# A change to a kernel

A Trainium2 kernel in Tile. Each change is traced through the code before it is run; then its result is given, and at the end why.

## The inputs

From the reference program:

~~~python
D_MODEL = 1024
BATCH = 1
SEQ = 512
DEPTH = 1
N_MIXERS = 2
RMS_EPS = 1e-6
MLA_HEADS = 8
QK_NOPE_DIM = 128
QK_ROPE_DIM = 64
V_HEAD_DIM = 128
Q_LORA_RANK = 384
KV_LORA_RANK = 256
ROPE_THETA = 10000.0
Q_BLOCK = 128
MLA_WIDTH = MLA_HEADS * V_HEAD_DIM
MLA_QK_DIM = QK_NOPE_DIM + QK_ROPE_DIM
MLA_IN_WIDTH = Q_LORA_RANK + KV_LORA_RANK + QK_ROPE_DIM + MLA_WIDTH
HYENA_WIDTH = D_MODEL
HYENA_ORDER = 2
SHORT_CONV = 3
POS_EMB_DIM = 33
POS_BANDS = (POS_EMB_DIM - 1) // 2
FILTER_HIDDEN = 64
N_DIRS = 2
DECAY_TARGET = 1e-2
FAST_DECAY_PCT = 0.3
SLOW_DECAY_PCT = 1.5
MIN_DECAY = math.log(DECAY_TARGET) / SLOW_DECAY_PCT
MAX_DECAY = math.log(DECAY_TARGET) / FAST_DECAY_PCT
FILTER_OUT_GAIN = 0.05
HYENA_IN_WIDTH = (HYENA_ORDER + 1) * HYENA_WIDTH + HYENA_WIDTH
GLA_HEADS = 4
GLA_DK = D_MODEL // 2
GLA_DV = D_MODEL
GLA_GATE_RANK = 16
GLA_TAU = 16.0
GLA_CHUNK = 64
DSA_HEADS = 8
DSA_HEAD_DIM = 128
DSA_LATENT = 256
IDX_HEADS = 8
IDX_DIM = 64
DSA_TOPK = 256
def setup_inputs(seed=0):
    out = dict(first_inputs(seed))
    for name, value in second_inputs(seed + 1).items():
        if name != "x":
            out[name + "_2"] = value
    return out
def setup_inputs(seed=0):
    import zlib
    import numpy as np
    out = dict(_drawn_inputs(seed))
    spreads = {}
    factors = {'l0_norm': 8.0,
     'l0_q_norm': 8.0,
     'l0_kv_norm': 8.0,
     'final_norm': 10.643,
     'gla_w_gate_up_2': 3.104,
     'gla_b_gate_2': 8.0,
     'gla_norm_g_2': 19.182,
     'dsa_kv_norm_g_2': 4.52,
     'norm2_g_2': 8.96}
    for name, (base, spread) in spreads.items():
        noise = np.random.default_rng([zlib.crc32(name.encode()), seed]).standard_normal(out[name].shape)
        drawn = base * np.exp(spread * noise) if base else spread * noise
        out[name] = __import__('jax').numpy.asarray(drawn.astype(out[name].dtype))
    for name, factor in factors.items():
        out[name] = (out[name] * factor).astype(out[name].dtype)
    return out
~~~

## The kernel

This version passes the check below. Parts that the changes do not touch are left out, as marked.

~~~python
import math
from contextlib import ExitStack
import numpy as np
import concourse.bass as bass
import concourse.tile as tile
from concourse import mybir
F32 = mybir.dt.float32
F32R = mybir.dt.float32r
I32 = mybir.dt.int32
U32 = mybir.dt.uint32
AF = mybir.ActivationFunctionType
OP = mybir.AluOpType
AX = mybir.AxisListType
PSUM = bass.MemoryType.PSUM
S = 512
D = 1024
KD = D // 128
EPS = 1e-6
NEG = -3.0e38
MARK = -3.4e38
BIG = -1.0e30
TD = 384
NE = 16384
NA = 28
# ... lines 25 to 30 stand in the diff
VEC = {}
_n = 0
for _name, _w in (("l0_norm", 8), ("q_norm", 3), ("kv_norm", 2), ("final_norm", 8), ("norm1", 8),
                  ("dsa_kv", 2), ("gla_norm", 8), ("norm2", 8), ("b_gate", 4), ("b_ada", 48)):
    VEC[_name] = _n
    _n += _w
NVEC = _n
class Build:
    def __init__(self, tc, ins, out, dbg=None, upto=9):
        self.tc, self.nc, self.i, self.out = tc, tc.nc, ins, out
        self.dbg = dbg or {}
        self.upto = upto
        self.late, self.after = [], []
    def t(self, pool, shape, tag, dt=F32, bufs=None, name=None):
        kw = {} if bufs is None else {"bufs": bufs}
        return pool.tile(list(shape), dt, name=name or tag, tag=tag, **kw)
    def bank(self, name="bank"):
        return self.ps.tile([128, 512], F32, name=name, tag="bank")
    def s2(self, dt=F32, shape=(128, 512), name="s2"):
        return self.sb.tile(list(shape), dt, name=name, tag="s2", bufs=8)
    def col(self, shape=(128, 1), dt=F32):
        return self.cp.tile(list(shape), dt, name="col", tag="col", bufs=24)
    def two_halves(self, name):
        t = [self.xp.tile([128, 2, 8, 256], F32R, name=f"{name}{n}", tag="X") for n in range(2)]
# ... lines 55 to 58 left out
    def split(self, hi, lo, src, pool=False):
        nc = self.nc
        nc.scalar.activation(hi, src, AF.Copy)
        e = nc.gpsimd if pool else nc.vector
        e.tensor_tensor(lo, src, hi.bitcast(F32), op=OP.subtract)
    def mm3(self, ps, wh, wl, ah, al, first, last):
        mm = self.nc.tensor.matmul
        mm(ps, wh, ah, start=first, stop=False)
        mm(ps, wh, al, start=False, stop=False)
        mm(ps, wl, ah, start=False, stop=last)
    def wraw(self, ap, shape):
        raw = self.ab.tile([128] + list(shape), F32, name="wr", tag="wr", bufs=2)
        self.nc.sync.dma_start(out=raw, in_=ap)
        return raw
    def wload(self, ap, shape, pool=False, raw=None):
        if raw is None:
            raw = self.wraw(ap, shape)
        hi = self.ab.tile([128] + list(shape), F32R, name="wh", tag="wh", bufs=3)
        lo = self.ab.tile([128] + list(shape), F32R, name="wl", tag="wl", bufs=3)
        self.split(hi, lo, raw, pool)
        return hi, lo
    def rsqrt(self, ps, scale, eps_col):
        nc = self.nc
        w = ps.shape[1]
        sd = self.s2(name="sd")[:, :w]
        nc.scalar.activation(sd, ps, AF.Sqrt, bias=eps_col, scale=scale)
        r = self.s2(name="rstd")[:, :w]
        nc.vector.reciprocal(r, sd)
        return r
    def square_sum(self, n):
        nc, acc, ps, held = self.nc, [], self.bank(), []
        def product(x, hs, start, stop, to=None):
            to = self.late if to is None else to
            to.append(lambda: nc.tensor.matmul(ps[:, hs], self.ones, x, start=start, stop=stop))
        def add(j, sq, hs=slice(0, 512)):
# ... lines 94 to 106 left out
            elif j == 0:
                acc.append(sq)
            else:
                nc.gpsimd.tensor_tensor(acc[0][:, hs], acc[0][:, hs], sq, op=OP.add)
        return ps, add
    def run_late(self, k):
        if k in (2, 5):
            for _ in range((len(self.late) + 1) // 2 if k == 2 else len(self.late)):
                self.late.pop(0)()
    def proj_halves(self, W, hi, lo, evict):
        halves = [slice(0, 256), slice(256, 512)]
        ws, pss = {}, {}
        steps = [(j, halves) for j in range(5)] + [(j, [hs]) for hs in halves for j in range(5, 8)]
        for j, hss in steps:
            if j not in ws:
                ws[j], pss[j] = self.wload(W[j], [KD, 128], j in (1, 3)), self.bank()
            (wh, wl), ps = ws[j], pss[j]
            for hs in hss:
                hf = hs.start // 256
                for k in range(KD):
                    self.mm3(ps[:, hs], wh[:, k], wl[:, k], hi[hf][:, k], lo[hf][:, k], k == 0, k == KD - 1)
                    if k == 5:
                        self.run_late(k)
            hs = slice(hss[0].start, hss[-1].stop)
            evict(j, hs, ps[:, hs])
    def proj_units(self, W, c0, n, hi, lo, evict, kt=KD, pool=False, raw=None, halves=0):
        ws = [self.wload(W[c0 + j], [kt, 128], pool) for j in range(halves)]
        pss = [self.bank() for _ in ws]
        for hf in range(2):
            hs = slice(256 * hf, 256 * hf + 256)
            for j, ((wh, wl), ps) in enumerate(zip(ws, pss)):
                for k in range(kt):
                    self.mm3(ps[:, hs], wh[:, k], wl[:, k], hi[:, k, hs], lo[:, k, hs], k == 0, k == kt - 1)
                    if not hf:
                        self.run_late(k)
                if hf:
                    evict(j, ps)
                yield
        for j in range(halves, n):
            wh, wl = self.wload(W[c0 + j], [kt, 128], pool and not (raw is not None and j < 2), raw if j == 0 else None)
            ps = self.bank()
            for k in range(kt):
                self.mm3(ps, wh[:, k], wl[:, k], hi[:, k], lo[:, k], k == 0, k == kt - 1)
                self.run_late(k)
                if k == 3:
                    yield
            evict(j, ps)
            yield
    def proj(self, *a, **k):
        for _ in self.proj_units(*a, **k):
            pass
# ... lines 158 to 164 left out
    def run(self):
        tc, nc = self.tc, self.nc
        with ExitStack() as es:
            self.es = es
            es.enter_context(tc.manual_schedule(engines={mybir.EngineType.PE}))
            pool = lambda name, **k: es.enter_context(tc.tile_pool(name=name, reuse_waits="tile", **k))
            self.cp = pool("cp", bufs=1)
            self.xp = pool("xp", bufs=4)
# ... lines 173 to 177 left out
            with tc.tile_pool(name="pa", bufs=1, reuse_waits="tile") as self.pa:
# ... lines 179 to 181 left out
            with tc.tile_pool(name="pb", bufs=1, reuse_waits="tile") as self.pb:
# ... lines 183 to 185 left out
            with tc.tile_pool(name="pc", bufs=1, reuse_waits="tile") as self.pc:
                self.phase_c(x3)
    def big(self, dt=F32, name="X"):
        return self.xp.tile([128, 8, 512], dt, name=name, tag="X")
    def consts(self):
# ... lines 191 to 194 left out
        self.ones = c.tile([128, 128], F32, name="ones")
        nc.vector.memset(self.ones, 1.0)
# ... lines 197 to 202 left out
    def late_consts(self):
# ... lines 204 to 211 left out
        self.ident = self.cp.tile([128, 128], F32, name="ident")
        nc.sync.dma_start(out=self.ident, in_=i["ident"])
# ... lines 214 to 222 left out
    def ada_cols(self, pool, j0, j1):
        nc, i = self.nc, self.i
        with self.tc.high_priority(offset=-600):
            for j in range(j0, j1):
# ... lines 227 to 229 left out
                nc.vector.scalar_tensor_tensor(junk, w, 1.0, self.sc, op0=OP.mult, op1=OP.mult,
                                               accum_out=self.adac(j, self.ada_raw))
    def adac(self, j, t=None, n=1):
        t = t or self.ada
        return t[0][:, j:j + n] if j < 16 else t[1][:, j - 16:j - 16 + n]
    def ada_end(self, part):
        nc = self.nc
        b0 = VEC["b_ada"]
        for n in range(2):
            b = self.vecs[:, b0 + 16 * n:b0 + 16 + 32 * n]
            if n == part:
                nc.vector.tensor_tensor(self.ada[n], self.ada_raw[n], b, op=OP.add)
        if part:
            n2 = self.vecs[:, VEC["norm2"]:VEC["norm2"] + 8]
            self.a2 = self.cp.tile([128, 8], F32, name="a2")
            nc.vector.scalar_tensor_tensor(self.a2, self.adac(32, n=8), 1.0, n2, op0=OP.add, op1=OP.mult)
# ... lines 246 to 249 left out
        nc.vector.scalar_tensor_tensor(self.a1, self.adac(8, n=8), 1.0, n1, op0=OP.add, op1=OP.mult)
        nc.vector.tensor_tensor(self.a1, self.a1, fn, op=OP.mult)
    def phase_a(self):
# ... lines 253 to 259 left out
        s0, add0 = self.square_sum(KD)
        for k in range(KD):
            g = self.vec("l0_norm", k)
            nc.scalar.activation(xh[:, k], xT[:, k], AF.Copy, scale=g)
            nc.vector.scalar_tensor_tensor(xl[:, k], xT[:, k], g, xh[:, k].bitcast(F32),
                                           op0=OP.mult, op1=OP.subtract)
# ... lines 266 to 273 left out
        raw = self.big(name="craw")
        sums, held = {}, []
        def ev_c(j, ps):
            nonlocal r0
            if j == 0 and r0 is None:
                def first():
                    nonlocal r0
                    for f in late0:
                        f()
                    r0 = self.rsqrt(s0, 1.0 / D, self.eps)
                    self.late_consts()
                    ev_c(0, ps)
                self.late += [lambda: None, first]
                return
            nc.vector.tensor_tensor(raw[:, j], ps, r0, op=OP.mult)
            if j < 5:
                sq = self.s2(name="sq")
                nc.scalar.activation(sq, raw[:, j], AF.Square)
                if j in (0, 3):
                    sums[j // 3] = self.square_sum(3 if j == 0 else 2)
                held.append(sq)
# ... lines 295 to 299 left out
        self.proj(i["w_a"], 0, 6, xh, xl, ev_c, pool=POOL_A, raw=w0)
# ... lines 301 to 309 left out
        ch = [cc[:, j] for j in range(5)]
        cl = [cc[:, 5 + j] for j in range(3)] + [c2[:, 0], c2[:, 1]]
        for j in range(5):
            g, r = (self.vec("q_norm", j), rq) if j < 3 else (self.vec("kv_norm", j - 3), rk)
            nc.vector.scalar_tensor_tensor(raw[:, j], raw[:, j], g, r, op0=OP.mult, op1=OP.mult)
            self.split(ch[j], cl[j], raw[:, j])
        kph = self.pa.tile([128, 512], F32R, name="kph", tag="kph", bufs=1)
        kpl = self.pa.tile([128, 512], F32R, name="kpl", tag="kpl", bufs=1)
        self.rope(raw[:, 5], kph, kpl)
# ... lines 319 to 322 left out
        def project(pair):
            wrh, wrl = self.wload(i["w_ur"][pair], [3, 128], True)
            kvh, kvl = self.wload(i["w_ukv"][pair], [2, 512], True)
            pr = self.bank()
            for k in range(3):
                self.mm3(pr, wrh[:, k], wrl[:, k], ch[k], cl[k], k == 0, k == 2)
            t1, t2 = self.s2(name="t1"), self.s2(name="t2")
            for b in range(4):
                nc.scalar.activation(t2[32 * b:32 * b + 32], pr[32 * (b ^ 1):32 * (b ^ 1) + 32], AF.Copy)
            nc.vector.tensor_tensor(t1, pr, self.cos, op=OP.mult)
            nc.vector.tensor_tensor(t2, t2, self.sin, op=OP.mult)
            nc.vector.tensor_tensor(t1, t1, t2, op=OP.add)
            qst = []
            for a in range(2):
                q = self.qk("qst")
                h_ = slice(64 * a, 64 * a + 64)
                l_ = slice(64 - 64 * a, 128 - 64 * a)
                nc.scalar.activation(q[h_], t1[h_], AF.Copy)
                nc.vector.tensor_tensor(q[l_], t1[h_], q[h_].bitcast(F32), op=OP.subtract)
                qst.append(q)
            yield
            vh = self.pa.tile([128, 4, 256], F32R, name="vh", tag="v", bufs=4)
            vl = self.pa.tile([128, 4, 256], F32R, name="vl", tag="v", bufs=4)
            for sj in range(4):
                ps = self.bank()
                sl = slice(128 * sj, 128 * sj + 128)
                for k in range(2):
                    self.mm3(ps[:, :256], ch[3 + k][:, sl], cl[3 + k][:, sl], kvh[:, k, 256:], kvl[:, k, 256:],
                             k == 0, k == 1)
                self.split(vh[:, sj], vl[:, sj], ps[:, :256])
                yield
            wqh, wql = self.wload(i["w_uq"][pair], [3, 256], True)
            for a in range(2):
                cs = slice(128 * a, 128 * a + 128)
                pk = self.bank()
                for k in range(2):
                    self.mm3(pk, kvh[:, k, cs], kvl[:, k, cs], ch[3 + k], cl[3 + k], k == 0, k == 1)
                kh, kl = self.qk("kh"), self.qk("kl")
                self.split(kh, kl, pk)
                yield
                pq = self.bank()
                for k in range(3):
                    self.mm3(pq, wqh[:, k, cs], wql[:, k, cs], ch[k], cl[k], k == 0, k == 2)
                qh, ql = self.qk("qh"), self.qk("ql")
                self.split(qh, ql, pq)
                st[pair, a] = [qh, ql, kh, kl, vh[:, :, cs], vl[:, :, cs], qst[a]]
                yield
        def attend():
            turns, sums = [], []
            for hd in range(8):
                qh, ql, kh, kl, vh, vl, qst = st[hd // 2, hd % 2]
                po = self.bank()
                for half in range(2):
                    ph = self.pa.tile([128, 4, 256], F32R, name="ph", tag="pT", bufs=4)
                    pl = self.pa.tile([128, 4, 256], F32R, name="pl", tag="pT", bufs=4)
                    for u in range(2):
                        ts_ = slice(256 * half + 128 * u, 256 * half + 128 * u + 128)
# ... lines 380 to 410 left out
        for _ in project(0):
            pass
        fl = fill()
        for n, _ in enumerate(attend()):
# ... lines 415 to 417 left out
        (s1, add1), (s2, add2) = self.square_sum(8), self.square_sum(8)
# ... lines 419 to 455 left out
        for hf in range(2):
            self.after.append(lambda hf=hf: store(slice(256 * hf, 256 * hf + 256)))
    def warm(self, ap):
        self.nc.scalar.activation(self.col(), ap, AF.Sqrt, scale=0.0)
    def modulate(self, x, a, s, r, hs):
        nc = self.nc
        def part(k0):
# ... lines 463 to 504 left out
    def phase_b(self):
        nc, i, tc = self.nc, self.i, self.tc
        hh, hl = self.hh, self.hl
        W = i["w_b"]
        pb = self.pb
        Y = lambda name, dt=F32: pb.tile([128, 8, 512], dt, name=name, tag="Y", bufs=2)
        ckv = pb.tile([128, 4, 512], F32R, name="ckv")
        ch, cl = [ckv[:, 0], ckv[:, 1]], [ckv[:, 2], ckv[:, 3]]
# ... lines 513 to 520 left out
        with tc.tile_pool(name="pg", bufs=1, reuse_waits="tile") as pg:
# ... lines 522 to 534 left out
            raw = [g2("raw0"), g2("raw1")]
            def index_scores(st, h):
                for tt in (1, 2, 3):
                    w = 128 * (tt + 1)
                    ps = self.bank()
                    ts_ = slice(128 * tt, 128 * tt + 128)
# ... lines 541 to 578 left out
            for n in (64, 128):
                f = self.s2(name="rsf")
                nc.sync.dma_start(out=f, in_=i[f"rs{n}"])
                rs.append(pg.tile([128, 512], mybir.dt.bfloat16, name=f"rs{n}"))
# ... lines 583 to 613 left out
            for h in range(4):
                bs = [self.bank() for _ in range(4)]
                for kk in range(2):
                    wh, wl = self.wload(i["w_gv"][h, kk], [4, 256])
                    for tt in range(4):
                        ts_ = slice(128 * tt, 128 * tt + 128)
# ... lines 620 to 640 left out
            ready = {}
# ... lines 642 to 661 left out
            def gla(h):
                qd, ki, ke, q2, k2, dec = ready.pop(h)
                p1, p2, p3 = self.bank(), self.bank(), self.bank()
                for n in range(3):
                    ns = slice(128 * n, 128 * n + 128)
# ... lines 667 to 669 left out
                for n in range(4):
                    ns = slice(128 * n, 128 * n + 128)
                    nc.tensor.matmul(p1[:, ns], ki[:, ns], qd[:, ns], start=True, stop=True)
                for n in range(4):
                    ns = slice(128 * n, 128 * n + 128)
# ... lines 675 to 686 left out
                for n in (1, 2):
                    nc.vector.scalar_tensor_tensor(S_[n], S_[n - 1], dec[:, n:n + 1],
                                                   kv[n // 2][:, 256 * (n % 2):256 * (n % 2) + 256],
                                                   op0=OP.mult, op1=OP.add)
                yield
                yield
                po = [self.bank(), self.bank()]
                for vt in range(2):
                    vs = slice(256 * h + 128 * vt, 256 * h + 128 * vt + 128)
                    for n in range(4):
                        ns = slice(128 * n, 128 * n + 128)
                        nc.tensor.matmul(po[vt][:, ns], gv[:, n, vs], a[:, ns], start=True, stop=(n == 0))
                        if n:
                            nc.tensor.matmul(po[vt][:, ns], S_[n - 1][:, 128 * vt:128 * vt + 128], q2[:, ns],
                                             start=False, stop=True)
                sq = [self.s2(name="sq") for _ in range(2)]
                for vt in range(2):
                    nc.scalar.activation(sq[vt], po[vt], AF.Square)
                yield
                ss = self.bank()
                for vt in range(2):
                    nc.tensor.matmul(ss, self.ones, sq[vt], start=(vt == 0), stop=(vt == 1))
                r = self.rsqrt(ss, 1.0 / 256, self.eps)
                for vt in range(2):
# ... lines 711 to 713 left out
                    if j not in silu:
                        next(fl)
                    nc.vector.tensor_tensor(o, o, silu[j], op=OP.mult)
                    self.split(ogh[:, j], ogl[:, j], o)
                yield
            fl = fill()
            decays(0)
            while 3 not in qk:
                next(fl)
            for h in range(4):
                for n, _ in enumerate(gla(h)):
                    if n == 0 and h < 3:
                        while 2 * h + 3 not in qk:
                            next(fl)
                        decays(h + 1)
                    next(fl, None)
                    if n % 2:
                        next(fl, None)
            for _ in fl:
                pass
        for tt in (1, 2, 3):
# ... lines 735 to 738 left out
            nc.vector.tensor_tensor(s[:, w - 128:], s[:, w - 128:], cm, op=OP.add)
            for _ in range(16):
# ... lines 741 to 746 left out
        t1 = Y("t1")
        def ev_b(j, ps):
            nc.scalar.activation(sgb[:, j], ps, AF.Copy)
        with tc.tile_pool(name="pz", bufs=1, reuse_waits="tile") as pz:
            self.ada_start(pz, AF.Sigmoid)
            for j in range(8):
                sg = self.s2(name="sga")
                def ev_z(_, ps):
                    nc.scalar.activation(sg, ps, AF.Sigmoid)
                def ev_a(_, ps):
# ... lines 757 to 762 left out
        odh, odl = self.big(F32R, "odh"), Y("odl", F32R)
        with tc.tile_pool(name="pd", bufs=1, reuse_waits="tile") as pd:
            st = {}
            qkt = lambda name: pd.tile([128, 512], F32R, name=name, tag="qk", bufs=7)
            def project(pair):
                wh, wl = self.wload(i["w_uk"][pair], [2, 512], True)
                vh = pd.tile([128, 4, 256], F32R, name="vh", tag="v", bufs=4)
                vl = pd.tile([128, 4, 256], F32R, name="vl", tag="v", bufs=4)
                for sj in range(4):
                    ps = self.bank()
                    sl = slice(128 * sj, 128 * sj + 128)
                    for k in range(2):
                        self.mm3(ps[:, :256], ch[k][:, sl], cl[k][:, sl], wh[:, k, 256:], wl[:, k, 256:], k == 0, k == 1)
                    self.split(vh[:, sj], vl[:, sj], ps[:, :256])
                    yield
                for a in range(2):
                    cs = slice(128 * a, 128 * a + 128)
                    pk = self.bank()
                    for k in range(2):
                        self.mm3(pk, wh[:, k, cs], wl[:, k, cs], ch[k], cl[k], k == 0, k == 1)
                    kh, kl = qkt("kh"), qkt("kl")
                    self.split(kh, kl, pk)
                    st[pair, a] = [kh, kl, vh[:, :, cs], vl[:, :, cs]]
                    yield
                    def ev_q(_, ps):
                        qh, ql = qkt("qh"), qkt("ql")
                        self.split(qh, ql, ps)
                        st[pair, a] += [qh, ql]
                    yield from self.proj_units(W, 40 + 2 * pair + a, 1, hh, hl, ev_q)
            def attend():
                turns, sums = [], []
                for hd in range(8):
                    while len(st.get((hd // 2, hd % 2), ())) < 6:
                        next(fl)
                    kh, kl, vh, vl, qh, ql = st[hd // 2, hd % 2]
                    po = self.bank()
                    for half in range(2):
                        ns = 2 * half + 2
                        ph = pd.tile([128, ns, 256], F32R, name="ph", tag=f"pT{half}", bufs=2)
                        pl = pd.tile([128, ns, 256], F32R, name="pl", tag=f"pT{half}", bufs=2)
# ... lines 803 to 805 left out
                        for u in range(2):
                            tt = 2 * half + u
                            w = max(256, 128 * (tt + 1))
                            ts_ = slice(128 * tt, 128 * tt + 128)
                            sc = self.bank()
                            self.mm3(sc[:, :w], qh[:, ts_], ql[:, ts_], kh[:, :w], kl[:, :w], True, True)
# ... lines 812 to 814 left out
                            nc.gpsimd.tensor_tensor(bias[:, :w], bias[:, :w], sel[tt][:, :w], op=OP.add)
                            nc.vector.scalar_tensor_tensor(bias[:, :w], sc[:, :w], 128 ** -0.5, bias[:, :w],
                                                           op0=OP.mult, op1=OP.add)
                            p = self.probs(bias, w, 1.0)
                            yield
                            if sums and sums[0][0] <= 4 * hd + tt:
                                sums.pop(0)[1]()
                            turns.append(lambda p=p, w=w, ph=ph, pl=pl, u=u: self.turn(p, w, ph, pl, u))
                            if len(turns) > 2:
                                turns.pop(0)()
                        sums.append((4 * hd + 2 * half + 4, lambda po=po, ph=ph, pl=pl, half=half, hd=hd, vh=vh, vl=vl:
                                     weigh(po, ph, pl, half, hd, vh, vl)))
                yield
                turns[0]()
                sums.pop(0)[1]()
                yield
                turns[1]()
                yield
                sums.pop(0)[1]()
            def weigh(po, ph, pl, half, hd, vh, vl):
                hs = slice(256 * half, 256 * half + 256)
                n = 2 * half + 2
                for sj in range(n):
                    self.mm3(po[:, hs], vh[:, sj], vl[:, sj], ph[:, sj], pl[:, sj], sj == 0, sj == n - 1)
                if half:
                    self.split(odh[:, hd], odl[:, hd], po)
            def fill():
                for pair in range(4):
                    yield from project(pair)
                    if pair:
                        c = sum(ZB[:pair - 1])
                        yield from self.proj_units(W, 32 + c, ZB[pair - 1], hh, hl, lambda j, ps, c=c: ev_b(c + j, ps))
            fl = fill()
            for n, _ in enumerate(attend()):
                for _ in range(int((n + 1) * RT[n >= 24]) - int(n * RT[n >= 24])):
                    next(fl, None)
            for _ in fl:
                pass
# ... lines 853 to 855 left out
        def ev_y(j, ps):
            y = self.s2(name="y")
            nc.vector.tensor_tensor(y, ps, sgb[:, j], op=OP.mult)
            nc.vector.tensor_tensor(y, y, t1[:, j], op=OP.add)
            for hf in range(2):
                self.split(yy[0][hf][:, j], yy[1][hf][:, j], y[:, 256 * hf:256 * hf + 256])
        self.proj(i["w_bb"], 0, 8, odh, odl, ev_y)
        x3 = self.big(name="x3")
        ss, add = self.square_sum(8)
        def ev_3(j, hs, ps):
            n = hs.stop - hs.start
            x = x3[:, j, hs]
            for q in range(0, n, 256):
                qs = slice(q, q + 256)
                xr = self.sb.tile([128, 256], F32, name="xr", tag="xr", bufs=2)
                nc.sync.dma_start(out=xr, in_=self.x2d[:, j, hs.start + q:hs.start + q + 256])
                nc.vector.scalar_tensor_tensor(x[:, qs], ps[:, qs], self.adac(16 + j), xr, op0=OP.mult, op1=OP.add)
# ... lines 873 to 875 left out
            add(j, sq, hs)
            if j == 3:
                self.warm(x[:, :1])
            if j == 7:
                self.late.append(lambda: norm(hs))
        def norm(hs):
            if hs.start == 0:
                self.hh, self.hl = self.big(F32R, "h2h"), self.big(F32R, "h2l")
            self.modulate(x3, self.a2, 24, self.rsqrt(ss[:, hs], 1.0 / D, self.eps), hs)
# ... lines 885 to 887 left out
    def phase_c(self, x3):
        nc, i, tc, pc = self.nc, self.i, self.tc, self.pc
        hh, hl = self.hh, self.hl
        NT = TD // 128
        gd = tc.dram_tile([TD // 32, 128, 128, 32], F32, name="gates_d")
        x3d = tc.dram_tile([4, 128, 1024], F32, name="x3_d")
        sub = pc.tile([128, 2, 128], F32, name="sub")
        nc.sync.dma_start(out=sub, in_=i["subT"])
        iota = pc.tile([128, 128], F32, name="iota")
        nc.sync.dma_start(out=iota, in_=i["iota"])
        idr = pc.tile([128, 128], F32R, name="idr")
        nc.scalar.activation(idr, self.ident, AF.Copy)
        vals = pc.tile([128, 4, 2, 8, 16], F32, name="vals")
        idxs = pc.tile([128, 4, 2, 8, 16], U32, name="idxs")
        coef = pc.tile([128, 128], F32, name="coef")
        sidx = pc.tile([128, 2, 128], I32, name="sidx")
        at = {}
        def a_units(j):
            wh, wl = au.pop(j, None) or self.wload(i["u"][j], [8, 128], early)
            ps = self.bank()
            for k in range(8):
                self.mm3(ps[:, :TD], wh[:, k], wl[:, k], hh[:, k, :TD], hl[:, k, :TD], k == 0, k == 7)
                if k == 2 and early:
                    au[j + 1] = self.wload(i["u"][j + 1], [8, 128], True)
                yield
            if j < 2 * NX and j % 2 == 0:
                a = spare[:, TD * (j // 2):TD * (j // 2) + TD]
            else:
                a = pc.tile([128, TD], F32, name="a", tag="a", bufs=NA + 1)
            nc.scalar.activation(a, ps[:, :TD], AF.Gelu)
            at[j] = a
        with tc.tile_pool(name="p1", bufs=1, reuse_waits="tile") as p1:
            def key_scores(q, h, side, S_):
# ... lines 921 to 924 left out
                nc.scalar.activation(S_[:, :, side], ps.rearrange("p (t n) -> p t n", n=128), AF.Copy)
# ... lines 926 to 928 left out
            def ev_q(j, ps):
# ... lines 930 to 933 left out
                nc.scalar.activation(q, ps, AF.Copy)
                self.late.append(lambda: key_scores(q, h, j % 2, S_[h]))
            self.proj(i["w_q"], 0, 16, hh, hl, ev_q, pool=True, halves=3)
            x3t = [None] * 4
            for tt in range(4):
                t = p1.tile([128, 1024], F32, name="x3t", tag="S_", bufs=3)
                for hf in range(2):
                    ps = self.bank()
                    for k in range(4):
                        nc.tensor.transpose(ps[:, 128 * k:128 * k + 128], x3[:, 4 * hf + k, 128 * tt:128 * tt + 128],
                                            self.ident)
                    nc.scalar.activation(t[:, 512 * hf:512 * hf + 512], ps, AF.Copy)
# ... lines 946 to 948 left out
        pr = self.es.enter_context(tc.tile_pool(name="pr", bufs=1, side="right", reuse_waits="tile"))
        more = pr.tile([128, 4, 1024], F32, name="rows")
        spare = more.rearrange("p n d -> p (n d)")
        early, au = True, {0: self.wload(i["u"][0], [8, 128], True)}
        def ahead():
            for j in range(NE // 128):
                yield from a_units(j)
        al = ahead()
        self.pulled = 0
        def pull(n):
            for _ in range(n):
                next(al, None)
                self.pulled += 1
        with tc.tile_pool(name="p2", bufs=1, reuse_waits="tile") as p2:
            ia, ib, gt = self.choose(0, NT, vals, idxs, p2)
            pull(8 * 27)
            Ts = []
            for tt in range(NT):
                ps = self.bank()
                for n, t in enumerate((ia, ib, gt)):
                    nc.tensor.transpose(ps[:, 128 * n:128 * n + 128], t[:, tt], self.ident)
                T = p2.tile([128, 3, 128], F32, name="T", tag="T", bufs=3)
                nc.scalar.activation(T, ps[:, :384].rearrange("p (n t) -> p n t", t=128), AF.Copy)
                Ts.append(T)
# ... lines 973 to 985 left out
            for c in range(TD // 32):
                gb = self.xp.tile([128, 128, 32], F32, name="gb", tag="X")
                for g in range(8 * c, 8 * c + 8):
                    if g + 1 < TD // 4:
                        oh[g + 1] = one_hots(g + 1)
                    o1, o2 = oh.pop(g)
# ... lines 992 to 996 left out
                    nc.scalar.activation(gb[:, :, gs:gs + 4].rearrange("p j t -> p t j"),
                                         ps.rearrange("p (t j) -> p t j", j=128), AF.Copy)
                nc.scalar.dma_start(out=gd[c], in_=gb)
            spx = self.xp.tile([128, 4, 1024], F32, name="spx", tag="X")
            h2t, ysp, rep, fg = [spx[:, n] for n in range(4)]
            n = TD // 32 - 1
            G = {0: spx[:, 2:].rearrange("p n d -> p (n d)")[:, :4 * TD].rearrange("p (c t) -> p c t", t=128)}
            nc.sync.dma_start(out=G[0][:, :n], in_=gd[:n, :, :4].rearrange("c p j t -> p c (j t)"))
            nc.scalar.activation(G[0][:, n], gb[:, :4].rearrange("p j t -> p (j t)"), AF.Copy)
            pull(8)
        rows = self.xp.tile([128, 4, 1024], F32, name="rows", tag="X")
        slots = [rows[:, n] for n in range(4)]
        for hf in range(2):
            ps = self.bank()
            for k in range(4):
                for n, part in enumerate((hh, hl)):
                    nc.tensor.matmul(ps[:, 128 * k:128 * k + 128], part[:, 4 * hf + k, TD:], idr,
                                     start=(n == 0), stop=(n == 1))
            nc.scalar.activation(h2t[:, 512 * hf:512 * hf + 512], ps, AF.Copy)
        with tc.tile_pool(name="p3", bufs=1, reuse_waits="tile") as p3:
            Y = [self.bank() for _ in range(2 * NT)]
            asp = p3.tile([128, 128], F32, name="asp")
            def gather(e):
                table = i["u_rows"] if e < 128 else i["v"].rearrange("j p d -> (j p) d")
                r = slots.pop(0)
                ix = sidx[:, e // 128, e % 128:e % 128 + 1]
                nc.gpsimd.indirect_dma_start(out=r, out_offset=None, in_=table,
                                             in_offset=bass.IndirectOffsetOnAxis(ap=ix, axis=0))
                return e, r
            def sparse(e, r):
                if e < 128:
                    junk = p3.tile([128, 1024], mybir.dt.bfloat16, name="junk", tag="junk", bufs=1)
                    nc.vector.scalar_tensor_tensor(junk, r, 1.0, h2t, op0=OP.mult, op1=OP.mult,
                                                   accum_out=asp[:, e:e + 1])
                    if e == 127:
                        nc.scalar.activation(asp, asp, AF.Gelu)
                        nc.vector.tensor_tensor(coef, coef, asp, op=OP.mult)
                    return
                e -= 128
                if e == 0:
                    nc.vector.tensor_scalar(ysp, r, coef[:, 0:1], None, op0=OP.mult)
# ... lines 1038 to 1044 stand in the diff
                w = p3.tile([128, TD], F32, name="w", tag="w", bufs=2)
# ... lines 1046 to 1076 stand in the diff
                ia, ib, gt = r
                for n, (x, y) in enumerate(((ia, ib), (ib, ia))):
                    nc.vector.scalar_tensor_tensor(sidx[:, n], x[:, 0], 128.0, y[:, 0], op0=OP.mult, op1=OP.add)
                nc.vector.tensor_copy(coef, gt[:, 0])
            early = False
            NJ = NE // 128
            es, got, ready = 0, [], NJ - self.pulled // 8 + NX
            last = ready + LAG
            ch, first = choosing(), None
            def used(j):
                share = [3 if 2 * NX < k < ready else 1 for k in range(first, last)]
# ... lines 1088 to 1122 stand in the diff
                if j == last:
                    xts = self.xp.tile([128, 4, 1024], F32, name="xts", tag="X")
                    f = i["final_g"]
                    nc.sync.dma_start(out=fg, in_=bass.AP(tensor=f.tensor, offset=f.offset, ap=[[0, 128], [1, 1024]]))
# ... lines 1127 to 1146 stand in the diff
        for n in range(2):
            m = v[:, 8 * n:8 * n + 8]
            nc.vector.max(m, s)
            nc.vector.max_index(ix[:, 8 * n:8 * n + 8], m, s)
            if n == 0:
                nc.vector.match_replace(s, m, s, MARK)
    def choose(self, *a):
        for r in self.choose_units(*a):
            pass
        return r
    def choose_units(self, t0, n, vals, idxs, pool):
        nc = self.nc
        def lt(shape, name, dt=F32, tag=None):
            return pool.tile([128, n] + list(shape), dt, name=name, tag=tag or name, bufs=1)
        flat = lambda t: t.rearrange("p n h k -> p (n h) k")
        m = 8 * n
        v1, v2 = [vals[:, t0:t0 + n, s] for s in (0, 1)]
        k1, k2 = lt([8, 16], "k1"), lt([8, 16], "k2")
        nc.vector.tensor_copy(k1, idxs[:, t0:t0 + n, 0])
        nc.vector.tensor_copy(k2, idxs[:, t0:t0 + n, 1])
        cand = lt([8, 50], "cand")
        best, ci = lt([8, 16], "best"), lt([8, 16], "ci", U32)
        for t in range(n):
            o = 0
            for a0, k, w in PAIRS:
                out = cand[:, t, :, o:o + k * w].rearrange("p h (a b) -> p h a b", b=w)
                nc.vector.tensor_tensor(out, v1[:, t, :, a0:a0 + k].unsqueeze(3).to_broadcast([128, 8, k, w]),
                                        v2[:, t, :, :w].unsqueeze(2).to_broadcast([128, 8, k, w]), op=OP.add)
                o += k * w
# ... lines 1176 to 1188 stand in the diff
        for a0, k, w in PAIRS:
            for _ in range(k):
                starts.append(o)
                o += w
        step = flat(lt([8, 16], "step"))
        nc.vector.tensor_tensor(step[:, :, 1:], k1[:, :, 1:], k1[:, :, :15], op=OP.subtract)
# ... lines 1195 to 1209 stand in the diff
        ia = flat(lt([8, 16], "ia", tag="k1"))
        nc.vector.tensor_copy(ia, ki)
        b = cf
        nc.vector.scalar_tensor_tensor(b, ia, 64.0, x, op0=OP.mult, op1=OP.subtract)
        ib = flat(lt([8, 16], "ib", tag="x"))
        nc.vector.tensor_copy(ib, k2[:, :, 0:1].to_broadcast(full))
        nc.vector.tensor_tensor(step[:, :, 1:], k2[:, :, 1:], k2[:, :, :15], op=OP.subtract)
        for a in range(1, 16):
# ... lines 1218 to 1224 stand in the diff
        nc.vector.reciprocal(sm, sm)
        nc.vector.tensor_tensor(gt, gt, sm.unsqueeze(2).to_broadcast(full), op=OP.mult)
        f = lambda t: t.rearrange("p (n h) k -> p n (h k)", h=8)
        yield f(ia), f(ib), f(gt)
def consts_host():
    inv = (1.0 / (10000.0 ** (np.arange(0, 64, 2, dtype=np.float32) / np.float32(64)))).astype(np.float32)
    ang = np.arange(S, dtype=np.float32)[:, None] * inv[None, :]
    cos, sin = np.cos(ang).T.astype(np.float32), np.sin(ang).T.astype(np.float32)
    c = np.concatenate([cos, cos, cos, cos], 0)
    s = np.concatenate([-sin, sin, -sin, sin], 0)
    p, u = np.arange(128)[:, None], np.arange(128)[None, :]
    r = {"cos": c, "sin": s, "ident": np.eye(128, dtype=np.float32)}
    r["dist"] = (p - np.arange(896)[None, :] + 384).astype(np.float32)
    r["sel0"] = np.where(np.arange(256)[None, :] <= p, 0.0, BIG).astype(np.float32)
    r["cm"] = np.where(u <= p, 0.0, NEG).astype(np.float32)
# ... lines 1240 to 1249 left out
def layout(g):
# ... lines 1251 to 1270 left out
    sp = np.zeros((D, 128), np.float32)
# ... lines 1272 to 1294 left out
def kernel(**inputs):
# ... lines 1296 to 1301 left out
    out = nc.dram_tensor("out_0", (S, D), F32, kind="ExternalOutput").ap()
# ... lines 1303 to 1305 left out
    return r.results[0]["out_0"].reshape(1, S, D)
~~~

## The check

Each version is built for the chip and then run in the instruction-level simulator with its race detector on. The run must end, and the outputs must be finite and agree with the reference within bounds. A version can fail by a data race, a semaphore race, a deadlock, NaN or inf, wrong values, a read of memory that it has not written, or a refusal by the build. The simulator fills memory that was never written with NaN and refuses most reads of bytes that still belong to an earlier tile. Tile gives a tile its slot at its first write; tiles of one tag take their slots in the order in which the code first writes them, while other ready work may be reordered; a deadlock over slots is found when the kernel is built.

## Change 1, to the kernel above

~~~diff
--- before.py
+++ after.py
@@ -25,6 +25,7 @@
 NX = 10
 POOL_U = (3,)
 POOL_A = True
+MERGE = 4
 LAG = 20
 ZB, RT = (0, 1, 7), (1.5, 1.1)
 PAIRS = ((0, 1, 16), (1, 1, 8), (2, 1, 5), (3, 1, 4), (4, 1, 3), (5, 3, 2), (8, 8, 1))
@@ -1038,7 +1039,8 @@
                 else:
                     nc.vector.scalar_tensor_tensor(ysp, r, coef[:, e:e + 1], ysp, op0=OP.mult, op1=OP.add)
             ws = {}
-            def weights(j):
+            def weights(j, between=lambda: None):
+                tail = j >= NJ - MERGE
                 if j % 4 == 1 and j + 3 < NJ:
                     g = G[j // 4 + 1] = p3.tile([128, TD // 32, 128], F32, name="G", tag="G", bufs=2)
                     nc.sync.dma_start(out=g, in_=gd[:, :, j + 3:j + 7].rearrange("c p j t -> p c (j t)"))
@@ -1046,31 +1048,46 @@
                 c = lambda t: t.rearrange("p (c t) -> p c t", t=32)
                 nc.vector.tensor_tensor(c(w), c(at.pop(j)), G[j // 4][:, :, 32 * (j % 4):32 * (j % 4) + 32],
                                         op=OP.mult)
-                wh = p3.tile([128, TD], F32R, name="wwh", tag="wwh", bufs=2)
-                wl = p3.tile([128, TD], F32R, name="wwl", tag="wwl", bufs=2)
-                self.split(wh, wl, w)
+                if tail:
+                    wh, wl = [pc.tile([128, TD], F32R, name=n, tag="a", bufs=NA + 1) for n in ("wwh", "wwl")]
+                else:
+                    wh = p3.tile([128, TD], F32R, name="wwh", tag="wwh", bufs=2)
+                    wl = p3.tile([128, TD], F32R, name="wwl", tag="wwl", bufs=2)
+                nc.scalar.activation(wh, w, AF.Copy)
+                between()
+                nc.vector.tensor_tensor(wl, w, wh.bitcast(F32), op=OP.subtract)
                 if j > ready and j % 2:
                     raw = self.wraw(i["v"][j], [1024])
                 else:
                     raw = p3.tile([128, 1024], F32, name="vr", tag="vr", bufs=2)
                     nc.sync.dma_start(out=raw, in_=i["v"][j])
-                vh, vl = self.wload(None, [1024], raw=raw)
+                if j == NJ - MERGE:
+                    vs = self.xp.tile([128, 2, 1024], F32R, name="vs", tag="X")
+                    vh, vl = vs[:, 0], vs[:, 1]
+                    self.split(vh, vl, raw)
+                else:
+                    vh, vl = self.wload(None, [1024], raw=raw)
                 ws[j] = wh, wl, vh, vl
-            def finish(tt):
-                t, xt = rows[:, tt], xts[:, tt]
-                if tt == 3:
-                    nc.vector.tensor_tensor(t, ysp, rep, op=OP.mult)
-                else:
-                    for n in range(2):
-                        ns = slice(512 * n, 512 * n + 512)
-                        nc.vector.tensor_tensor(t[:, ns], Y[2 * tt + n], rep[:, ns], op=OP.mult)
+            def residual(tt, ns, y):
+                t, xt = rows[:, tt, ns], xts[:, tt, ns]
+                for s_, part in y:
+                    nc.vector.tensor_tensor(rows[:, tt, s_], part, rep[:, s_], op=OP.mult)
                 nc.vector.tensor_tensor(t, t, xt, op=OP.add)
-                ss, sd, r = self.col(), self.col(), self.col()
+                ss = self.col()
                 nc.scalar.activation(xt, t, AF.Square, accum_out=ss)
+                return ss
+            def root(ss):
+                sd = self.col()
                 nc.scalar.activation(sd, ss, AF.Sqrt, bias=self.eps, scale=1.0 / D)
+                return sd
+            def finish(tt, sd, halves=1):
+                r = self.col()
                 nc.vector.reciprocal(r, sd)
-                nc.vector.scalar_tensor_tensor(t, t, r, fg, op0=OP.mult, op1=OP.mult)
-                nc.sync.dma_start(out=self.out[128 * tt:128 * tt + 128], in_=t)
+                for n in range(halves):
+                    ns = slice(n * D // halves, (n + 1) * D // halves)
+                    t = rows[:, tt, ns]
+                    nc.vector.scalar_tensor_tensor(t, t, r, fg[:, ns], op0=OP.mult, op1=OP.mult)
+                    nc.sync.dma_start(out=self.out[128 * tt:128 * tt + 128, ns], in_=t)
             def choosing():
                 for r in self.choose_units(3, 1, vals, idxs, p3):
                     yield
@@ -1088,35 +1105,46 @@
                 return 256 * sum(share[:j - first]) // sum(share)
             pool_order = tc.manual_schedule(engines={mybir.EngineType.Pool, mybir.EngineType.DVE})
             pool_order.__enter__()
+            def products(tt, n, jj):
+                ts_, ns = slice(128 * tt, 128 * tt + 128), slice(512 * n, 512 * n + 512)
+                wh, wl, vh, vl = ws[jj]
+                y = Y[2 * tt + n]
+                nc.tensor.matmul(y, wh[:, ts_], vh[:, ns], start=(jj == 0), stop=False)
+                nc.tensor.matmul(y, wh[:, ts_], vl[:, ns], start=False, stop=False)
+                nc.tensor.matmul(y, wl[:, ts_], vh[:, ns], start=False, stop=(jj == NJ - 1))
+            halves = [slice(0, 512), slice(512, 1024)]
+            every = slice(0, 1024)
             for j in range(NJ):
+                full = not (j < 2 * NX and j % 2 == 0) and j < ready
+                done = [0]
+                def other(n):
+                    nonlocal first
+                    while done[0] < n and first is None:
+                        done[0] += 1
+                        if next(ch, 0) == 0:
+                            first = j
+                    if first is not None and got and got[0][0] < used(j):
+                        slots.append(got[0][1])
+                        sparse(*got.pop(0))
+                        return True
                 if j == 0:
                     weights(0)
-                if not (j < 2 * NX and j % 2 == 0):
+                if full or j == ready:
                     pull(8)
                 if j == 2 * NX:
                     slots += [more[:, n] for n in range(4)]
                 if j + 1 < NJ:
-                    weights(j + 1)
-                if j == NJ - 2:
+                    weights(j + 1, lambda: other(1))
+                if NJ - MERGE <= j < NJ - 1:
                     continue
-                for tt in range(NT):
-                    ts_ = slice(128 * tt, 128 * tt + 128)
-                    for jj in ((j,) if j < NJ - 2 else (j - 1, j)):
-                        wh, wl, vh, vl = ws[jj]
+                if j < NJ - 1:
+                    for tt in range(NT):
                         for n in range(2):
-                            ns = slice(512 * n, 512 * n + 512)
-                            y = Y[2 * tt + n]
-                            nc.tensor.matmul(y, wh[:, ts_], vh[:, ns], start=(jj == 0), stop=False)
-                            nc.tensor.matmul(y, wh[:, ts_], vl[:, ns], start=False, stop=False)
-                            nc.tensor.matmul(y, wl[:, ts_], vh[:, ns], start=False, stop=(jj == NJ - 1))
-                ws.pop(j)
-                for _ in range(2):
-                    if first is None and next(ch, 0) == 0:
-                        first = j
+                            products(tt, n, j)
+                    ws.pop(j)
+                while other(3 if full else 1):
+                    pass
                 if first is not None:
-                    while got and got[0][0] < used(j):
-                        slots.append(got[0][1])
-                        sparse(*got.pop(0))
                     while es < 256 and slots:
                         got.append(gather(es))
                         es += 1
@@ -1127,20 +1155,40 @@
                 if 0 <= (j - last) // 2 < 4 and (j - last) % 2 == 0:
                     tt = 3 - (j - last) // 2
                     nc.sync.dma_start(out=xts[:, tt], in_=x3d[tt])
+                if j == last + 1:
+                    assert es == 256 and not got
+                    dg = more[:, 0]
+                    for k in range(8):
+                        nc.vector.tensor_scalar(dg[:, 128 * k:128 * k + 128], self.ident, self.adac(40 + k), None,
+                                                op0=OP.mult)
                 if j == last + 2:
-                    assert es == 256 and not got
-                    for hf in range(2):
+                    for hs in halves:
                         ps = self.bank()
-                        for k in range(4):
-                            dg = p3.tile([128, 128], F32, name="dg", tag="dg", bufs=1)
-                            c = 40 + 4 * hf + k
-                            nc.vector.tensor_scalar(dg, self.ident, self.adac(c), None, op0=OP.mult)
-                            nc.tensor.matmul(ps[:, 128 * k:128 * k + 128], self.ones, dg, start=True, stop=True)
-                        nc.scalar.activation(rep[:, 512 * hf:512 * hf + 512], ps, AF.Copy)
+                        nc.tensor.matmul(ps, self.ones, dg[:, hs], start=True, stop=True)
+                        nc.scalar.activation(rep[:, hs], ps, AF.Copy)
+                if j == last + 3:
+                    sd = root(residual(3, every, [(every, ysp)]))
                 if j == last + 4:
-                    finish(3)
-            for tt in range(NT):
-                finish(tt)
+                    finish(3, sd)
+            end = range(NJ - MERGE, NJ)
+            sds = []
+            for tt in range(NT - 1):
+                for jj in end:
+                    for n in range(2):
+                        products(tt, n, jj)
+            for n in range(2):
+                for jj in end:
+                    products(NT - 1, n, jj)
+            for tt in range(NT - 1):
+                sd = root(residual(tt, every, list(zip(halves, Y[2 * tt:2 * tt + 2]))))
+                if tt < NT - 2:
+                    finish(tt, sd)
+            tt = NT - 1
+            s0 = residual(tt, halves[0], [(halves[0], Y[2 * tt])])
+            finish(tt - 1, sd)
+            s1 = residual(tt, halves[1], [(halves[1], Y[2 * tt + 1])])
+            nc.vector.tensor_tensor(s1, s1, s0, op=OP.add)
+            finish(tt, root(s1), 2)
             pool_order.__exit__(None, None, None)
     def top16(self, s, v, ix):
         nc = self.nc
@@ -1176,13 +1224,13 @@
             yield
             for h in range(8):
                 self.top16(cand[:, t, h], best[:, t, h], ci[:, t, h])
-                if h % 2:
-                    yield
+                yield
         best, cf, k1, k2, ci = [flat(t) for t in (best, lt([8, 16], "cf"), k1, k2, ci)]
         full = [128, m, 16]
         gt = flat(lt([8, 16], "gt"))
         nc.vector.tensor_tensor(gt, best, best[:, :, 0:1].to_broadcast(full), op=OP.subtract)
-        nc.scalar.activation(gt, gt, AF.Exp)
+        if n > 1:
+            nc.scalar.activation(gt, gt, AF.Exp)
         yield
         nc.vector.tensor_copy(cf, ci)
         starts, o = [], 0
@@ -1195,15 +1243,16 @@
         for a in range(1, 16):
             nc.vector.tensor_scalar(step[:, :, a], step[:, :, a], 64.0, float(starts[a] - starts[a - 1]),
                                     op0=OP.mult, op1=OP.add)
-            if a % 8 == 7:
-                yield
+        yield
+        if n == 1:
+            nc.scalar.activation(gt, gt, AF.Exp)
         x, y = flat(lt([8, 16], "x")), flat(lt([8, 16], "y", tag="best"))
         nc.vector.scalar_tensor_tensor(x, k1[:, :, 0:1].to_broadcast(full), 64.0, cf, op0=OP.mult, op1=OP.subtract)
         for a in range(1, 16):
             nc.vector.scalar_tensor_tensor(y, cf, float(starts[a]), step[:, :, a:a + 1].to_broadcast(full),
                                            op0=OP.is_ge, op1=OP.mult)
             nc.vector.tensor_tensor(x, x, y, op=OP.add)
-            if a % 5 == 0:
+            if a % 2 == 0:
                 yield
         ki = flat(lt([8, 16], "ki", I32, tag="ci"))
         nc.vector.tensor_scalar(ki, x, 1.0 / 64, None, op0=OP.mult)
@@ -1218,7 +1267,7 @@
             nc.vector.scalar_tensor_tensor(y, b, float(a), step[:, :, a:a + 1].to_broadcast(full),
                                            op0=OP.is_ge, op1=OP.mult)
             nc.vector.tensor_tensor(ib, ib, y, op=OP.add)
-            if a % 5 == 0:
+            if a % 2 == 0:
                 yield
         sm = lt([8], "sm").rearrange("p n h -> p (n h)")
         nc.vector.tensor_reduce(sm, gt, axis=AX.X, op=OP.add)
~~~

### Trace

1. Hunks in order.
 - `MERGE = 4` is new. `LAG = 20`, `NX = 10` and `NA = 28` stay.
 - `weights` takes a `between` callback. For j >= 124, `wh`/`wl` come from `pc` tag "a" (29 slots), and at j = 124 `vh`/`vl` come from an `xp` tile "X" (4 slots).
 - `finish` splits into `residual`, `root` and `finish`, with `ns` slices of `rows`, `xts`, `rep` and `fg`.
 - The main loop gains `products` and `other`, a new pull condition and a wider `continue`.
 - `dg` moves from `p3` to `more[:, 0]`, and the `rep` matmul becomes 512 wide.
 - The tail multiplies j = 124..127 together and normalises by halves.
 - `choose_units` has different yields and a later Exp when n is 1.

2. Tag "a" in the tail. The eight new tiles are [128, 384] of 4-byte elements, the same size as "a". Units 0..127 less the ten in `spare` make 118 tiles, so the new ones are tiles 119 to 126. The last reuses the slot of tile 97 at the earliest, near unit 106, whose `at.pop` read is long before j = 124. These slots close.

3. Tag "wh"/"wl" has three slots. Chunks 125, 126 and 127 must live together until the end, and 124 sits in `vs`. Chunk 125 takes the slot of 122, whose products were issued at j = 122. Three fit in three. The new `vs` needs an X slot: `spx` and `rows` live on, and `hh` and `hl` end with the last pull, so `xts` takes one and `vs` the other. This closes if the pulls end before j = 123.

4. Do the pulls end? Let P be `self.pulled // 8` before the loop; then `ready = 128 - P + 10`. Loop pulls happen at j < ready except for ten even j, which is ready - 10 = 128 - P units, so 128 in all. The generator then rests at the last yield of unit 127, before its Gelu. `if full or j == ready: pull(8)` runs that Gelu. Nothing is lost.

5. Sparse work. `used(last)` is 256, and `other` is drained by `while other(...)` before the gathers. At j = last - 1 `used` is about 255, so one entry may remain, drained at j = last. The assertion at `last + 1` is consistent with that, provided `choosing` ends early enough; up to three steps per full j is ample for some thirty yields. `more[:, 0]` is then free for `dg`, and `rows[:, 3]` is free at `last + 3`.

6. `rep` is `spx[:, 2]`, shared with `G[0]`, last read at j = 3. The `rep` matmul is fp32 with 512 columns, one bank, two fp32 operands in SBUF. The Trainium skill limits one matmul output to one 2 KiB bank, and this fits exactly. Bank use: `Y` holds six, leaving two for the `rep` pair.

7. The wider `continue`. The old line skipped only j = 126. The new `if NJ - MERGE <= j < NJ - 1: continue` skips everything after it for j = 124, 125 and 126. After it stand the `xts` tile, the loads, the `rep` steps and `finish(3, sd)`. Do any of those fall in 124..126?

8. The loads are `if 0 <= (j - last) // 2 < 4 and (j - last) % 2 == 0`, at j = last, last + 2, last + 4 and last + 6, filling `xts[:, 3]`, `[:, 2]`, `[:, 1]` and `[:, 0]`. All four must run at j <= 123, or at 127. So `last <= 117`, `ready <= 97`, P >= 41. A value of last = 121 puts the fourth load at 127 but the third at 125, which is skipped.

9. What is P? Printed: `pull(8 * 27)` gives 27 units and the closing `pull(8)` gives 1. The pulls in the one-hot loop stand in omitted lines, so P is not stated. The old version must load all four pieces around its single skip of 126: last <= 119 (P >= 39) or last = 121 (P = 37).

10. An upper indication comes from slots. After 8P pulls, units 0..P-2 have run their Gelu, since the Gelu follows the eighth yield. Ten went to `spare` once P - 2 >= 18, so P - 11 "a" tiles are live before any `at.pop` of an odd unit. With `bufs=NA + 1` = 29, P = 40 fills the slots exactly. P = 41 would ask for a thirtieth tile, whose Gelu waits for `weights(1)`. That is not proved impossible, but the slot count is plainly fitted to 40 or less. The group loop has 12 x 8 = 96 trips; one pull each would give 12 units, and 27 + 12 + 1 = 40.

11. Run with P = 40: ready = 98, last = 118. The loads fall at j = 118, 120, 122 and 124. `rep` is at 120, `residual(3, ...)` at 121 and `finish(3, sd)` at 122, all run. At j = 124 the `continue` is taken, so `xts[:, 0]` is never loaded; at j = 127, (127 - 118) // 2 = 4 fails the test. With P = 39, last = 119 and the fourth load at 125 is skipped likewise. With P = 37, the load of `xts[:, 1]` and `finish(3)` at 125 are skipped.

12. Who reads those bytes? The tail starts with `residual(0, every, ...)`, which does `nc.vector.tensor_tensor(t, t, xt, op=OP.add)` with `xt = xts[:, 0]`. The `xts` slot came from an ended X tile, and that quarter has no write under this tile. The later Square write into `xt` comes after the read. No other printed line fills it.

13. Remaining places. In `choose_units`, `gt` for n = 1 is exponentiated after the `step` loop and before `sm` reduces it, so its value is unchanged. The second-half norm adds `s0` into `s1` before `root(s1)`; both are fp32 columns. In the tail, each `Y` bank still gets chunks 124 to 127 in order with `stop` only at 127, and `start` only at j = 0, so accumulation holds.

14. Weighing. The slots, the pulls and the accumulation close. The one open place is the fourth `xts` load, pushed into the skipped trips for each P below 41 that the old version allowed. Hidden pulls leave P unproved, but 29 slots of "a" point to 40. The forecast is a read of `xts[:, 0]` that was not written under that tile; a pass remains if the omitted lines bring P to 41 or more.

Verdict before the run: it reads memory that it has not written, or goes out of bounds (chance of passing: 34 in 100).

### Result

The version read memory that it had not written, or went out of bounds.

~~~text
RuntimeError: Attempt to read data for sbuf tensor xts_20285 (id: 3111) accessed memory that's potentially conflicting with
  - h2l_8295 (line 190, 
~~~

## Trying a fix

Steps 7, 11 and 12 found this fault. `xts_20285`, id 3111, is the late tile in tag "X"; `h2l_8295` of line 190 is the earlier `hl`, whose bytes lie under the likely unloaded `xts[:, 0]`. The message is cut there. Consecutive chunks can carry the four loads.

~~~diff
--- before.py
+++ after.py
@@ -1153,6 +1153,6 @@
                     f = i["final_g"]
                     nc.sync.dma_start(out=fg, in_=bass.AP(tensor=f.tensor, offset=f.offset, ap=[[0, 128], [1, 1024]]))
-                if 0 <= (j - last) // 2 < 4 and (j - last) % 2 == 0:
-                    tt = 3 - (j - last) // 2
+                if 0 <= j - last < 4:
+                    tt = 3 - (j - last)
                     nc.sync.dma_start(out=xts[:, tt], in_=x3d[tt])
                 if j == last + 1:
~~~

With the likely `last` of 118, the pieces load at 118 to 121, all before the skip at 124; 119 and 120 also fit. Piece 3 still comes first, before its residual. No tile or byte is added. The risk is a hidden pull count giving `last` of 121, which would still skip one load, or a second fault in the merged tail that the first read hid; both seem less likely. Chance of passing: 82 in 100.

The patched version passed the check.

The run bears out that spreading the loads over consecutive trips cures the lost load; the patched version was not run on a chip. The forecast's "119 and 120 also fit" holds for the loads alone: with `last` at 120, `finish(3, sd)` would fall at 124 and be skipped. `last` rests on left-out pulls, so 118 was a guess. The patch gives up the loads' two-trip spacing; placing the load above the `continue` is another place.

## Why change 1 failed

A load keyed to the loop index has to fall on a trip that reaches it before its bytes are read; the rule comes from the code's own `continue`, and the check refuses most reads of bytes that still belong to an earlier tile.

Before the change only j = 126 was skipped, and the load trips missed it. With 39 or 40 units pulled before the loop, the counts that the runs leave open, the changed code puts the fourth load at j = 125 or 124, which the wider `continue` skips, so `xts[:, 0]` is read without having been loaded.

A chip run, not run, would be harmed: by the code, rows 0 to 127 would get stale bytes as their residual.

The trace in hindsight. Steps 7, 8, 11 and 12 decided it.

Step 3 errs in "Chunk 125 takes the slot of 122": with 124 in `vs`, the three-slot order 121, 122, 123, 125 gives it 121's slot; the step's conclusion stands. Step 6's "last read at j = 3" is off a trip: `G[0]` is last read in `weights(3)`, called at j = 2. Step 14 errs in saying that the fourth load is skipped for each P below 41 that the old version allowed: at P = 37 that load falls at j = 127 and runs, and the third, at 125, is the one skipped, as steps 8 and 11 have it.

Steps 9 to 11 rested on left-out pulls; forty was inferred from 29 slots and a guess of one pull per group trip. The pass of the patched version excludes 37 units: `finish(3, sd)` would still fall at 125. It does not separate 39 from 40.

To carry over. When a change widens a `continue` over trips of a loop, list every step below it that is keyed to the loop index and check that each one's trip still falls outside the skipped range, or that its work is done elsewhere before it is needed, as the products of chunks 124 to 126 are here.
